# A change to a kernel

A Trainium2 kernel in Tile. Each change is traced through the code before it is run; then its result is given, and at the end why.

## The inputs

From the reference program:

~~~python
D_MODEL = 1024
BATCH = 1
SEQ = 1024
DEPTH = 2
PLE_DIM = 256
HEAD_DIM = 64
DA_HEADS = 4
DA_V = 2 * HEAD_DIM
DA_QK = DA_HEADS * 2 * HEAD_DIM
DA_WIDTH = DA_HEADS * DA_V
MLA_HEADS = 8
MLA_NOPE = 64
MLA_ROPE = 32
MLA_V = 64
MLA_Q_RANK = 256
MLA_KV_RANK = 128
MLA_WIDTH = MLA_HEADS * MLA_V
SW_HEADS = 8
SW_KV_HEADS = 2
SW_GROUP = SW_HEADS // SW_KV_HEADS
SW_WINDOW = 128
SW_WIDTH = SW_HEADS * HEAD_DIM
N_BRANCHES = 3
REL_BUCKETS = 32
REL_MAX_DIST = 128
BIAS_HEADS = DA_HEADS + SW_HEADS
Q_BLOCK = 128
ROPE_THETA = 10000.0
EPS = 1e-6
NEG = -1e30
IN_SIZES = (DA_QK, DA_QK, DA_WIDTH, DA_WIDTH,
            MLA_Q_RANK, MLA_KV_RANK, MLA_ROPE, MLA_WIDTH,
            SW_HEADS * HEAD_DIM, SW_KV_HEADS * HEAD_DIM, SW_KV_HEADS * HEAD_DIM, SW_WIDTH,
            N_BRANCHES * D_MODEL)
IN_TOTAL = sum(IN_SIZES)
kernel_name = "hybrid_diffattn_mla_swa_gated_merge"
_drawn_inputs = setup_inputs
def setup_inputs(seed: int = 0) -> dict:
    key = jax.random.key(seed)
    ks = jax.random.split(key, 24)
    f32 = jnp.float32
    def nrm(k, shape, scale):
        return jax.random.normal(k, shape, f32) * scale
    def gain(k, shape):
        return 1.0 + 0.05 * jax.random.normal(k, shape, f32)
    start = jax.random.randint(ks[2], (BATCH, 1), 0, 4096, dtype=jnp.int32)
    positions = start + jnp.arange(SEQ, dtype=jnp.int32)[None, :]
    return {
        "x": nrm(ks[0], (BATCH, SEQ, D_MODEL), 1.0),
        "p": nrm(ks[1], (DEPTH, BATCH, SEQ, PLE_DIM), 1.0),
        "positions": positions,
        "rel_bias": nrm(ks[3], (REL_BUCKETS, BIAS_HEADS), 0.3),
        "norm_pre": gain(ks[4], (DEPTH, D_MODEL)),
        "norm_post": gain(ks[5], (DEPTH, D_MODEL)),
        "w_in": nrm(ks[6], (DEPTH, D_MODEL, IN_TOTAL), D_MODEL ** -0.5),
        "da_lambda": nrm(ks[7], (DEPTH, 4, HEAD_DIM), 0.1),
        "da_subln": gain(ks[8], (DEPTH, DA_V)),
        "mla_q_norm": gain(ks[9], (DEPTH, MLA_Q_RANK)),
        "mla_w_qb": nrm(ks[10], (DEPTH, MLA_Q_RANK, MLA_HEADS * (MLA_NOPE + MLA_ROPE)), MLA_Q_RANK ** -0.5),
        "mla_kv_norm": gain(ks[11], (DEPTH, MLA_KV_RANK)),
        "mla_w_kvb": nrm(ks[12], (DEPTH, MLA_KV_RANK, MLA_HEADS * (MLA_NOPE + MLA_V)), MLA_KV_RANK ** -0.5),
        "sw_sinks": nrm(ks[13], (DEPTH, SW_HEADS), 0.5),
        "w_br_a": nrm(ks[14], (DEPTH, DA_WIDTH, D_MODEL), DA_WIDTH ** -0.5),
        "w_br_b": nrm(ks[15], (DEPTH, MLA_WIDTH, D_MODEL), MLA_WIDTH ** -0.5),
        "w_br_c": nrm(ks[16], (DEPTH, SW_WIDTH, D_MODEL), SW_WIDTH ** -0.5),
        "w_out": nrm(ks[17], (DEPTH, D_MODEL, D_MODEL), D_MODEL ** -0.5),
        "w_ple_gate": nrm(ks[18], (DEPTH, D_MODEL, D_MODEL), D_MODEL ** -0.5),
        "w_ple_proj": nrm(ks[19], (DEPTH, PLE_DIM, D_MODEL), PLE_DIM ** -0.5),
    }
def setup_inputs(seed=0):
    import zlib
    import numpy as np
    out = dict(_drawn_inputs(seed))
    spreads = {}
    factors = {'mla_q_norm': 6.614, 'mla_kv_norm': 3.902, 'sw_sinks': 8.0}
    for name, (base, spread) in spreads.items():
        noise = np.random.default_rng([zlib.crc32(name.encode()), seed]).standard_normal(out[name].shape)
        drawn = base * np.exp(spread * noise) if base else spread * noise
        out[name] = __import__('jax').numpy.asarray(drawn.astype(out[name].dtype))
    for name, factor in factors.items():
        out[name] = (out[name] * factor).astype(out[name].dtype)
    return out
~~~

## The kernel

This version passes the check below. Parts that the changes do not touch are left out, as marked.

~~~python
import math
from contextlib import ExitStack
import numpy as np
import concourse.bacc as _bacc
import concourse.bass as bass
import concourse.tile as tile
from concourse import mybir
from concourse.bass_utils import run_bass_kernel_spmd
F32 = mybir.dt.float32
F32R = mybir.dt.float32r
I32 = mybir.dt.int32
AF = mybir.ActivationFunctionType
ALU = mybir.AluOpType
AX = mybir.AxisListType
P = 128
S = 1024
D = 1024
DEPTH = 2
KT = D // P
# ... lines 20 to 22 left out
FILL = (3, 2, 2, 1, 1, 5, 3)
BANKS = dict(mm=3, av=1, sc=2, tr=2)
OFF = dict(aq=0, ak=512, av=1024, az=1536, bq=2048, bkv=2304, bkr=2432, bz=2464,
           cq=2976, ck=3488, cv=3616, cz=3744, g=4256)
# ... lines 27 to 47 left out
class Builder:
    def __init__(self, tc, ctx, io):
        self.tc, self.nc, self.ctx, self.io = tc, tc.nc, ctx, io
        self.n = 0
    def uid(self, s):
        self.n += 1
        return f"{s}_{self.n}"
# ... lines 55 to 57 left out
    def copy(self, eng, out, in_, scale=None):
# ... lines 59 to 70 left out
    def split(self, H, L, src, he="a", le="v", scale=None):
        nc = self.nc
        self.copy(he, H, src, scale)
        h = H.bitcast(F32)
        if scale is None:
            (nc.vector if le == "v" else nc.gpsimd).tensor_tensor(L, src, h, ALU.subtract)
        else:
            nc.vector.scalar_tensor_tensor(L, src, scale, h, ALU.mult, ALU.subtract)
    def keep(self, ins):
        return self.tc.keep_in_program_order(ins)
    def mm(self, ps, terms):
        n = len(terms)
        for i, (w, x) in enumerate(terms):
            self.nc.tensor.matmul(ps, w, x, start=i == 0, stop=i == n - 1)
    def setup(self):
        nc, io = self.nc, self.io
        cp = self.pool("const")
        self.cp = cp
        self.big = self.pool("big")
# ... lines 90 to 124 left out
        self.ps = self.pool("psum", space=bass.MemoryType.PSUM)
        self.dr = self.pool("dram", space=bass.MemoryType.DRAM)
        self.xT_d = self.dr.tile([D, S], F32, name="xT_d")
        self.o_d = {(l, b): self.dr.tile([512, S], F32, name=f"o_d{l}{b}")
                    for l in range(DEPTH) for b in "abc"}
        self.g_d = self.dr.tile([3 * D, S], F32, name="g_d")
        self.z_d = {(l, b): self.dr.tile([512, S], F32, name=f"z_d{l}{b}")
# ... lines 132 to 136 left out
        self.vecs = [{"pre": pre[l]} for l in range(DEPTH)]
    def setup_vecs(self):
        nc, io, cp = self.nc, self.io, self.cp
# ... lines 140 to 150 left out
    def setup_lambda(self, tp):
        nc, io = self.nc, self.io
        for l in range(DEPTH):
# ... lines 154 to 160 left out
            sm = tp.tile([P, 2], F32, tag="sm", name=f"sm{l}")
# ... lines 162 to 168 left out
            sub = self.cp.tile([P, 1], F32, name=f"sub{l}")
# ... lines 170 to 240 left out
    def load_raw(self, src, pool=None, bufs=2, tag="w"):
        kt, n = src.shape[0] // P, src.shape[1]
        raw = (pool or self.w).tile([P, kt, n], F32, tag=tag + "r", bufs=bufs, name=self.uid("wr"))
        self.nc.sync.dma_start(raw, src.rearrange("(k p) n -> p k n", p=P))
        return raw
    def load_w(self, src, arr=None, le="v", pool=None, bufs=2, tag="w"):
        pool = pool or self.w
        kt, n = src.shape[0] // P, src.shape[1]
        raw = self.W0.pop(0) if self.W0 else self.load_raw(src, pool, bufs, tag)
        if arr is not None:
            return arr(raw)
        H = pool.tile([P, kt, n], F32R, tag=tag + "H", bufs=bufs, name=self.uid("wH"))
        L = pool.tile([P, kt, n], F32R, tag=tag + "L", bufs=bufs, name=self.uid("wL"))
        with self.tc.high_priority():
            self.split(H, L, raw, he="a", le=le)
        return H, L
    def psum(self, tag):
        return self.ps.tile([P, 512], F32, tag=tag, bufs=BANKS[tag],
                            name=self.uid(tag))
# ... lines 260 to 270 left out
    def unit(self, W, kts, rhs, evac, c0=0, halves=(0, 1), m=P, tag="mm"):
        H, L = W
        for hf in halves:
            ps = self.psum(tag)
            yield from self.group(ps[:m], kts, lambda kt: (H[:, kt, c0:c0 + m], L[:, kt, c0:c0 + m]),
                                  lambda kt: rhs[hf][kt])
            with self.tc.high_priority():
                evac(hf, ps)
            yield
    def big_tiles(self):
        return [[tuple(self.big.tile([P, 512], F32R, tag="big", bufs=32, name=self.uid("big"))
# ... lines 282 to 284 left out
    def later(self, *gens, front=False):
        gens = list(gens)
        if front:
            i = 1 if self.fillers and self.fillers[0] is self.started else 0
            self.fillers[i:i] = gens
        else:
            self.fillers += gens
        return gens
    def fill(self, n):
        while n > 0 and self.fillers:
            self.started = self.fillers[0]
            try:
                next(self.fillers[0])
                n -= 1
            except StopIteration:
                self.fillers.pop(0)
    def drain(self, *gens):
        if self.fillers and self.fillers[0] is self.started and self.started not in gens:
            gens = (self.started, *gens)
        for g in gens:
            for _ in g:
                pass
            if g in self.fillers:
                self.fillers.remove(g)
    @staticmethod
    def by_halves(*units):
        for hf in range(2):
            for u in units:
                for _ in range(5):
                    next(u)
        for u in units:
            next(u, None)
    def weave(self, gen, n):
        for _ in gen:
            self.fill(n)
    def sq_add(self, pool, st, src, eng="g"):
        nc = self.nc
        if st is None:
            acc = pool.tile([P, 512], F32, tag="acc", bufs=2, name=self.uid("acc"))
            nc.scalar.activation(acc, src, AF.Square)
            return acc
        sq = pool.tile([P, 512], F32, tag="sq", bufs=2, name=self.uid("sq"))
        nc.scalar.activation(sq, src, AF.Square)
        (nc.gpsimd if eng == "g" else nc.vector).tensor_tensor(st, st, sq, ALU.add)
        return st
    def rstd(self, pool, acc, n):
        nc = self.nc
        ps = self.psum("tr")
# ... lines 333 to 335 left out
        st = pool.tile([P, 4], F32, tag="rs", bufs=2, name=self.uid("rs"))
        nc.scalar.activation(st, ps[:, 0:4], AF.Sqrt, bias=self.eps, scale=1.0 / n)
        nc.vector.reciprocal(st, st)
        dg = pool.tile([P, 4, P], F32, tag="dg", bufs=1, name=self.uid("dg"))
        rs = self.psum("tr")
        for t in range(4):
            nc.vector.tensor_scalar(dg[:, t], self.ident, st[:, t:t + 1], None, ALU.mult)
# ... lines 343 to 345 left out
    def norm_split(self, pool, x, w, rs, H, L, he="a", le="v"):
# ... lines 347 to 349 left out
        self.split(H, L, m, he, le)
    def entry(self):
        nc = self.nc
        w = self.vecs[0]["pre"]
        self.hT = self.big_tiles()
        pl = self.pe
        for hf in range(2):
            xs = self.x0[hf * 4:hf * 4 + 4]
            for x in xs:
                sq = pl.tile([P, D], F32, tag="xsq", bufs=1, name=self.uid("xsq"))
                st = pl.tile([P, 2], F32, tag="xst", bufs=4, name=self.uid("xst"))
                nc.scalar.activation(sq, x, AF.Square, accum_out=st[:, 0:1])
                nc.scalar.activation(st[:, 0:1], st[:, 0:1], AF.Sqrt, bias=self.eps, scale=1.0 / D)
                nc.vector.reciprocal(st[:, 1:2], st[:, 0:1])
                nc.vector.tensor_scalar(x, x, st[:, 1:2], None, ALU.mult)
            for kt in range(KT):
                ps = self.psum("sc" if kt % 2 else "tr")
# ... lines 367 to 369 left out
                H, L = self.hT[hf][kt]
                wk = w[:, kt:kt + 1]
                nc.scalar.activation(H, ps, AF.Copy, scale=wk)
                nc.vector.scalar_tensor_tensor(L, ps, wk, H.bitcast(F32), ALU.mult, ALU.subtract)
    def z_unit(self, l, b, j):
        W = self.load_w(self.win(l, OFF[b + "z"] + j * P))
        def evac(hf, ps):
            st = self.zp.tile([P, 512], F32, tag="zs", bufs=2, name=self.uid("zs"))
            self.copy("a", st, ps)
            self.nc.sync.dma_start(
                self.z_d[l, b][j * P:(j + 1) * P, hf * 512:(hf + 1) * 512], st)
        yield from self.unit(W, KT, self.hT, evac)
    def g_unit(self, l, bi, j):
        W = self.load_w(self.win(l, OFF["g"] + bi * D + j * P))
        def evac(hf, ps):
            st = self.zp.tile([P, 512], F32, tag="zs", bufs=2, name=self.uid("zs"))
            self.copy("a", st, ps)
# ... lines 387 to 407 stand in the diff
        def evac(hf, ps):
            vT = pool.tile([P, 512], F32, tag="vT", bufs=1, name=self.uid("vT"))
            self.copy("a", vT, ps)
            tr = self.psum("tr")
            for t in range(4):
                self.nc.tensor.transpose(tr[:, t * P:(t + 1) * P], vT[:, t * P:(t + 1) * P], self.ident)
            put(hf, tr.rearrange("p (t d) -> p t d", t=4))
        yield from self.unit(W, KT, self.hT, evac)
    def put_rows(self, pool, l, b, R):
        n = R.shape[1]
        tr = self.psum("tr")
        self.nc.tensor.transpose(tr[:n, 0:P], R, self.ident)
# ... lines 420 to 422 left out
    def wt_tiles(self, pool, bufs=2):
        return tuple(pool.tile([P, 512], F32R, tag=t, bufs=bufs, name=self.uid(t)) for t in ("wtH", "wtL"))
    def diag_tiles(self, pool):
        self.diag = [tuple(pool.tile([P, 512], F32R, name=self.uid("wd")) for _ in range(2))
                     for _ in range(2)]
# ... lines 428 to 430 left out
    def sw(self, l):
        nc = self.nc
        with ExitStack() as ctx:
            pl = self.pool("sw", ctx)
            sink = pl.tile([P, 8], F32, name=self.uid("sink"))
            nc.gpsimd.dma_start(sink, self.io["sw_sinks"][l:l + 1, :].to_broadcast([P, 8]))
            bias = pl.tile([P, 8, 256], F32, name=self.uid("swb"))
            nc.gpsimd.dma_start(bias, self.bias_ap(4, 8))
            pe = self.pool("swe", ctx, side="right")
            kA = [pe.tile([P, S], F32R, name=self.uid("kA")) for _ in range(2)]
            qs = [pe.tile([P, S], F32R, name=self.uid("q")) for _ in range(2)]
            kB = [pl.tile([P, S], F32R, name=self.uid("kB")) for _ in range(2)]
            qs += [pl.tile([P, S], F32R, name=self.uid("q")) for _ in range(6)]
            Vp = pl.tile([P, 2, 2, 4, P], F32R, name=self.uid("Vp"))
            self.sums = pl.tile([P, 8, 8], F32, name=self.uid("sums"))
            R = pl.tile([P, 8, 8], F32, name=self.uid("R"))
            def put(hf, tr):
# ... lines 448 to 459 stand in the diff
                    self.drain(*rest)
                    if not l:
                        self.setup_vecs()
                        self.setup_lambda(pl)
                        self.setup_trig(pl)
                for i in range(8):
                    t = self.sw_tile(l, pl, g, i, bias, sink, qs, kA[g], kB[g], Vp)
                    next(t)
                    self.fill(FILL[0])
                    if late:
                        next(late, None)
                    late = t
            self.fill(FILL[0])
            next(late, None)
            nc.vector.reciprocal(R, self.sums)
            self.put_rows(pl, l, "c", R.rearrange("p h i -> p (h i)"))
            self.fill(FILL[5])
    def sw_tile(self, l, pl, g, i, bias, sink, qs, kA, kB, Vp):
        nc = self.nc
        v = self.vecs[l]
        k0 = 0 if i else P
# ... lines 481 to 492 stand in the diff
            pss.append(ps)
        sk = sink[:, g * 4:g * 4 + 4]
        st = pl.tile([P, 3, 4], F32, tag="st", bufs=4, name=self.uid("st"))
        nm, sm, es = st[:, 0], st[:, 1], st[:, 2]
        nc.vector.tensor_tensor(mx, mx, sk, ALU.max)
        nc.vector.tensor_scalar(nm, mx, -1.0, None, ALU.mult)
        nc.vector.tensor_tensor(es, sk, mx, ALU.subtract)
        nc.scalar.activation(es, es, AF.Exp)
        e = pl.tile([P, 4, 256], F32, tag="e", bufs=3, name=self.uid("e"))
        for h in range(4):
            nc.scalar.activation(e[:, h, k0:], pss[h // 2][:, h % 2, k0:], AF.Exp,
                                 bias=nm[:, h:h + 1], accum_out=sm[:, h:h + 1])
        nc.vector.tensor_tensor(self.sums[:, g * 4:g * 4 + 4, i], sm, es, ALU.add)
        yield
        terms = []
        for kk in range(nk):
            tr = self.psum("tr")
            for h in range(4):
                self.nc.tensor.transpose(tr[:, h * P:(h + 1) * P], e[:, h, k0 + kk * P:k0 + (kk + 1) * P],
                                    self.ident)
            H, L = self.wt_tiles(pl, 3)
            self.split(H, L, tr)
# ... lines 515 to 517 left out
        av = self.psum("sc" if i % 2 else "av")
        self.mm(av, terms)
        o = self.fold_halves(pl, av, 512)
        nc.sync.dma_start(
            self.o_d[l, "c"][g * 256:(g + 1) * 256, i * P:(i + 1) * P].rearrange("(h d) q -> d h q", d=64),
            o.rearrange("p (h q) -> p h q", h=4))
    def fold_halves(self, pl, av, n):
        lo = self.zp.tile([64, n], F32, tag="o", bufs=2, name=self.uid("lo"))
        self.copy("a", lo, av[64:128, :n])
        self.nc.vector.tensor_tensor(lo, av[0:64, :n], lo, ALU.add)
        return lo
# ... lines 529 to 538 left out
    def rows(self, pl, n, terms, near, sums):
        nc = self.nc
        ch = self.chunks(n)
        st = pl.tile([P, 2], F32, tag="st", bufs=8, name=self.uid("st"))
        pss = []
        for c, (k0, w) in enumerate(ch):
            ps = self.psum("sc")
            self.mm(ps[:, :w], [(q, k[:, k0:k0 + w]) for q, k in terms])
            near(ps, k0, w)
            nc.vector.tensor_reduce(st[:, c:c + 1], ps[:, :w], AX.X, ALU.max, negate=len(ch) == 1)
            pss.append(ps)
        if len(ch) == 2:
            nc.vector.tensor_reduce(st[:, 0:1], st[:, 0:2], AX.X, ALU.max, negate=True)
        e = pl.tile([P, S], F32, tag="e", bufs=4, name=self.uid("e"))
        for c, (k0, w) in enumerate(ch):
# ... lines 554 to 559 stand in the diff
        av = self.av = self.psum("av")
        self.square_sums(av)
        def add(last):
            for i, (w, x) in enumerate(terms):
                self.nc.tensor.matmul(av[:, 0:256], w, x, start=self.first and not i,
                            stop=last and i == len(terms) - 1)
            self.first = self.first and not terms
            terms.clear()
        self.first = True
        for kp in range(b + 1):
            tr = self.psum("tr")
            if kp == b:
                self.diag.reverse()
            H, L = self.diag[0] if kp == b else self.wt_tiles(pl)
# ... lines 574 to 580 left out
            self.split(H[:, z:], L[:, z:], tr[:, z:])
# ... lines 582 to 585 left out
            yield
# ... lines 587 to 594 left out
            self.squares = None
    def da(self, l):
        nc = self.nc
        v = self.vecs[l]
        with ExitStack() as ctx:
            pl = self.pool("da", ctx)
            bias = pl.tile([P, 4, 256], F32, name=self.uid("dab"))
            nc.sync.dma_start(bias, self.bias_ap(0, 4))
            heads = []
            self.diag_tiles(pl)
            s0 = pl.tile([P, 4, 8], F32, name=self.uid("s0"))
            ms = pl.tile([P, 4, 8], F32, name=self.uid("ms"))
# ... lines 607 to 622 stand in the diff
                self.weave(g, 1)
            late = iter(())
            for h in range(4):
                nxt = []
                for b in range(4):
                    late = self.da_block(l, pl, h, b, heads[h], bias, late)
                    if not b and h < 3:
                        nxt = self.later(*prep(h + 1), front=True)
                self.drain(*nxt)
            self.weave(late, FILL[1])
            self.square_sums(self.psum("av"))
            f = lambda t: t.rearrange("p h i -> p (h i)")
# ... lines 635 to 638 left out
            nc.scalar.activation(ms, ms, AF.Sqrt, bias=self.eps, scale=1.0 / P)
            nc.vector.reciprocal(ms, ms)
            nc.vector.tensor_tensor(ms, ms, s0, ALU.mult)
            self.put_rows(pl, l, "a", ms)
            self.fill(FILL[6])
    def da_block(self, l, pl, h, b, t, bias, late):
        nc = self.nc
        nlam = self.vecs[l]["nlam"]
        ws = []
        for i in (2 * b, 2 * b + 1):
            n = (i + 1) * P
            es = []
            def near(ps, k0, w):
                a = max(n - 256, k0)
                if a < k0 + w:
# ... lines 654 to 666 stand in the diff
                nc.vector.tensor_tensor(s0, sm[:, 0:1], sm[:, 1:2], ALU.add)
                nc.vector.tensor_tensor(sm[:, 2:3], sm[:, 2:3], sm[:, 3:4], ALU.add)
            else:
                nc.gpsimd.tensor_copy(s0, sm[:, 0:1])
            nc.vector.reciprocal(sm[:, 4:5], sm[:, 2:3])
            nc.vector.scalar_tensor_tensor(sm[:, 5:6], sm[:, 4:5], nlam, s0, ALU.mult, ALU.mult)
            nc.vector.scalar_tensor_tensor(
                e0[:, :n], e1[:, :n], sm[:, 5:6], e0[:, :n], ALU.mult, ALU.add)
            ws.append(e0)
            next(late, None)
            self.fill(FILL[1])
        self.weave(late, FILL[2])
        def vterms(kt, H, L):
            return [(t["VH"][:, kt], H), (t["VH"][:, kt], L), (t["VL"][:, kt], H)]
        def rest():
            yield from self.weighted(pl, ws, b, vterms)
# ... lines 683 to 688 left out
            nc.sync.dma_start(self.o_d[l, "a"][h * P:(h + 1) * P, b * 256:(b + 1) * 256], o)
        return rest()
    def mla(self, l):
        nc, io = self.nc, self.io
        v = self.vecs[l]
        with ExitStack() as ctx:
            pl = self.pool("mla", ctx)
            kH = [pl.tile([P, S], F32R, name=self.uid("kH")) for _ in range(2)]
            kL = [pl.tile([P, S], F32R, name=self.uid("kL")) for _ in range(2)]
            cq = [[tuple(pl.tile([P, 512], F32R, name=self.uid("cq")) for _ in range(2))
                   for _ in range(2)] for _ in range(2)]
            ckv = [[tuple(pl.tile([P, 512], F32R, name=self.uid("ckv")) for _ in range(2))]
                   for _ in range(2)]
            tq = pl.tile([P, S], F32, name=self.uid("tq"))
# ... lines 703 to 706 left out
            with ExitStack() as c2:
                self.mla_entry(l, self.pool("mlan", c2), kH, kL, cq, ckv)
# ... lines 709 to 711 left out
            sums = pl.tile([P, 8, 8, 2], F32, name=self.uid("sums"))
            nc.gpsimd.memset(sums, 0.0)
            self.sums = sums
            def prep(h):
                def arr(raw):
                    H = self.w.tile([P, 2, P], F32R, tag="wH", bufs=2, name=self.uid("wH"))
                    L = self.w.tile([P, 2, P], F32R, tag="wL", bufs=2, name=self.uid("wL"))
                    with self.tc.high_priority():
                        for d0, s0, n in ((0, 0, 96), (96, 80, 16), (112, 64, 16)):
                            self.split(H[:, :, d0:d0 + n], L[:, :, d0:d0 + n], raw[:, :, s0:s0 + n])
                    return H, L
                W = self.load_w(io["mla_w_qb"][l][:, h * 96:(h + 1) * 96], arr)
                qH, qL = (pq.tile([P, S], F32R, tag=t, bufs=2, name=self.uid(t)) for t in ("qH", "qL"))
                def evac_q(hf, ps):
                    sl = slice(hf * 512, hf * 512 + 512)
                    m = pq.tile([P, 512], F32, tag="m", bufs=1, name=self.uid("m"))
                    nc.vector.tensor_tensor(m, ps, tq[:, sl], ALU.mult)
                    self.split(qH[:, sl], qL[:, sl], m)
                yield from self.unit(W, 2, cq, evac_q)
                heads.setdefault(h, {})["q"] = qH, qL
            def prep_kv(h):
                u = h % 2
                vp = pl.tile([P, 8, P], F32R, tag="vp", bufs=2, name=self.uid("vp"))
                def evac_kv(hf, ps):
                    sl = slice(hf * 512, hf * 512 + 512)
                    vT = pl.tile([P, 512], F32, tag="vT", name=self.uid("vT"))
                    self.copy("a", vT, ps)
                    self.split(kH[u][0:64, sl], kL[u][0:64, sl], vT[0:64], le="g")
                    tr = self.psum("tr")
# ... lines 741 to 743 left out
                    t4 = slice(hf * 4, hf * 4 + 4)
                    self.split(vp[:, t4, 0:64], vp[:, t4, 64:128],
                               tr[:, 0:256].rearrange("p (t d) -> p t d", t=4))
                W = self.load_w(io["mla_w_kvb"][l][:, h * P:(h + 1) * P])
                yield from self.unit(W, 1, ckv, evac_kv)
                heads.setdefault(h, {}).update(k=(kH[u], kL[u]), vp=vp)
            self.weave(prep(0), 2)
            self.weave(prep_kv(0), 2)
            late = iter(())
            for h in range(8):
                nxt = []
                for b in range(4):
                    late = self.mla_block(l, pl, h, b, late=late, **heads[h])
                    if b == 1 and h < 7:
                        nxt += self.later(prep(h + 1), front=True)
                    if b == 2 and h < 7:
                        nxt += self.later(prep_kv(h + 1), front=True)
                self.drain(*nxt)
            self.weave(late, FILL[3])
            R = pl.tile([P, 8, 8], F32, name=self.uid("R"))
            nc.vector.tensor_tensor(R, sums[:, :, :, 0], sums[:, :, :, 1], ALU.add)
            nc.vector.reciprocal(R, R)
            self.put_rows(pl, l, "b", R.rearrange("p h i -> p (h i)"))
    def mla_entry(self, l, p2, kH, kL, cq, ckv):
        nc = self.nc
        v = self.vecs[l]
        N = 416
        WH = p2.tile([P, KT, N], F32R, name=self.uid("WH"))
        WL = p2.tile([P, KT, N], F32R, name=self.uid("WL"))
        for c in range(4):
            sl = slice(2 * c, 2 * c + 2)
            raw = self.w.tile([P, 2, N], F32, tag="wr", bufs=2, name=self.uid("wr"))
            nc.sync.dma_start(
                raw, self.io["w_in"][l][c * 256:(c + 1) * 256, OFF["bq"]:OFF["bq"] + N]
                .rearrange("(k p) n -> p k n", p=P))
            self.split(WH[:, sl], WL[:, sl], raw)
        for hf in range(2):
            raws = []
            st = p2.tile([P, 2, 4], F32, tag="st", bufs=2, name=self.uid("st"))
            for t in range(4):
                ps = self.psum("mm")
                sl = slice(t * P, (t + 1) * P)
                self.weave(self.group(ps[:, :N], KT,
                                      lambda kt: tuple(x[:, sl] for x in self.hT[hf][kt]),
                                      lambda kt: (WH[:, kt], WL[:, kt])), 1)
                r = p2.tile([P, 512], F32, tag="raw", bufs=5, name=self.uid("raw"))
                nc.vector.tensor_copy(r[:, :N], ps[:, :N])
                sq = p2.tile([P, 256], F32, tag="sq", bufs=2, name=self.uid("sq"))
                nc.scalar.activation(sq, ps[:, 0:256], AF.Square, accum_out=st[:, 0, t:t + 1])
                nc.scalar.activation(sq[:, 0:P], ps[:, 256:384], AF.Square, accum_out=st[:, 1, t:t + 1])
# ... lines 794 to 803 left out
                raws.append(r)
            for a, n in ((0, 256.0), (1, 128.0)):
                nc.scalar.activation(st[:, a], st[:, a], AF.Sqrt, bias=self.eps, scale=1.0 / n)
            nc.vector.reciprocal(st, st)
            for t in range(4):
                for a, sl in ((0, slice(0, 256)), (1, slice(256, 384))):
                    nc.vector.tensor_scalar(raws[t][:, sl], raws[t][:, sl], st[:, a, t:t + 1], None, ALU.mult)
            for j in range(4):
                tr = self.psum("tr")
                for t in range(4):
                    self.nc.tensor.transpose(tr[:, t * P:(t + 1) * P], raws[t][:, j * P:(j + 1) * P], self.ident)
                if j < 3:
                    H, L = cq[hf][j] if j < 2 else ckv[hf][0]
                    w = v["qn"][:, j:j + 1] if j < 2 else v["kvn"]
                    nc.scalar.activation(H, tr, AF.Copy, scale=w)
                    nc.vector.scalar_tensor_tensor(L, tr, w, H.bitcast(F32), ALU.mult, ALU.subtract)
                else:
                    sl = slice(hf * 512, hf * 512 + 512)
                    for u in range(2):
                        self.split(kH[u][64:128, sl], kL[u][64:128, sl], tr[64:128])
    def mla_block(self, l, pl, h, b, q, k, vp, late):
        nc = self.nc
        ws = []
        for i in (2 * b, 2 * b + 1):
            n = (i + 1) * P
            def near(ps, k0, w):
                if k0 + w == n:
                    nc.vector.tensor_tensor(ps[:, w - P:w], ps[:, w - P:w], self.cmask, ALU.add)
            qH, qL = (x[:, i * P:(i + 1) * P] for x in q)
            ws.append(self.rows(pl, n, [(qH, k[0]), (qH, k[1]), (qL, k[0])], near,
                                self.sums[:, h, i]))
            next(late, None)
            self.fill(FILL[3])
        self.weave(late, FILL[4])
        def vterms(kt, H, L):
            return [(vp[:, kt], H), (vp[:, kt], L)]
        def rest():
            yield from self.weighted(pl, ws, b, vterms)
            o = self.fold_halves(pl, self.av, 256)
            nc.sync.dma_start(self.o_d[l, "b"][h * 64:(h + 1) * 64, b * 256:(b + 1) * 256], o)
# ... lines 844 to 904 stand in the diff
                            nc.vector.tensor_tensor(yy, ps, sh, ALU.mult)
                            return
                        nc.vector.tensor_tensor(sh, ps, sh, ALU.mult)
                        if b == "b":
                            nc.gpsimd.tensor_tensor(yy, sh, yy, ALU.add)
                        else:
                            nc.vector.tensor_tensor(yy, sh, yy, ALU.add)
# ... lines 912 to 949 stand in the diff
        with ExitStack() as ctx:
            pl = self.pool("tail", ctx)
            pT = [[tuple(pl.tile([P, 512], F32R, name=self.uid("pT")) for _ in range(2))
                   for _ in range(2)] for _ in range(2)]
            def load_p(hf):
                pt = pl.tile([P, 4, PLE], F32, tag="pt", name=self.uid("pt"))
                nc.sync.dma_start(
                    pt, io["p"][l, 0, hf * 512:(hf + 1) * 512, :].rearrange("(t p) d -> p t d", p=P))
                for kt in range(2):
                    tr = self.psum("tr")
                    for t in range(4):
                        self.nc.tensor.transpose(tr[:, t * P:(t + 1) * P], pt[:, t, kt * P:(kt + 1) * P],
                                            self.ident)
                    self.split(*pT[hf][kt], tr)
            xn = [[pl.tile([P, 512], F32, name=self.uid("xn")) for _ in range(KT)] for _ in range(2)]
# ... lines 965 to 967 left out
            for hf in range(2):
                acc, xs = None, []
                if not l:
                    for t in range(4):
                        x = px.tile([P, D], F32, tag="x", bufs=4, name=self.uid("x"))
                        r0 = (hf * 4 + t) * P
                        nc.sync.dma_start(x, io["x"][0, r0:r0 + P, :])
                        xs.append(x)
                for j in range(KT):
                    W = self.load_w(io["w_out"][l][:, j * P:(j + 1) * P], le="v")
                    def evac(h_, ps):
                        nonlocal acc
                        nc.vector.tensor_copy(xn[hf][j], ps)
                        acc = self.sq_add(pl, acc, ps, "v" if j == KT - 1 else "g")
                    self.drain(self.unit(W, KT, self.yT, evac, halves=(hf,)))
                    if j == KT - 1:
                        load_p(hf)
                rs = self.rstd(pl, acc, D)
                for j in range(KT):
# ... lines 987 to 990 left out
                    else:
                        xo = self.psum("tr")
# ... lines 993 to 998 left out
                    self.split(*xnT[hf][j], x, le="g")
            c2.close()
# ... lines 1001 to 1004 left out
            def put_out(hf, j):
                for t in range(4):
                    tr = self.psum("tr")
# ... lines 1008 to 1013 left out
                    nc.sync.dma_start(io["out"][r0:r0 + P, j * P:(j + 4) * P], ot)
                    yield
            for hf in range(2):
                acc = None
                for j in range(KT):
                    if j % 4 == 0:
                        Wp = self.load_w(io["w_ple_proj"][l][:, j * P:(j + 4) * P], pool=pl, tag="p", bufs=1)
                    W = self.load_w(io["w_ple_gate"][l][:, j * P:(j + 1) * P], le="v")
                    x = xn[hf][j]
                    sg = pl.tile([P, 512], F32, tag="sg", bufs=2, name=self.uid("sg"))
                    def evac_p(h_, ps):
                        self.pp = ps
                    def evac_g(h_, ps):
                        nc.scalar.activation(sg, ps, AF.Sigmoid)
                    self.drain(self.unit(W, KT, xnT, evac_g, halves=(hf,)))
                    for _ in done:
                        pass
                    self.drain(self.unit(Wp, 2, pT, evac_p, c0=(j % 4) * P, halves=(hf,), tag="sc"))
                    end = j == KT - 1
                    nc.vector.tensor_tensor(sg, sg, self.pp, ALU.mult)
                    (nc.vector if end else nc.gpsimd).tensor_tensor(x, x, sg, ALU.add)
# ... lines 1035 to 1039 left out
                if not last:
                    rs = self.rstd(pl, acc, D)
                    for kt in range(KT):
                        self.norm_split(pl, xn[hf][kt], self.vecs[l + 1]["pre"][:, kt:kt + 1], rs,
                                        *self.hT[hf][kt], le="g" if kt % 2 else "v")
            for _ in done:
                pass
    def build(self):
        self.setup()
        self.fillers, self.started, self.squares = [], None, None
# ... lines 1050 to 1053 left out
        for l in range(DEPTH):
# ... lines 1055 to 1059 left out
            if self.fillers:
                self.drain(self.fillers[0])
            self.drain(*zs)
# ... lines 1063 to 1070 left out
def kernel(**inputs):
# ... lines 1072 to 1074 left out
    io = {n: nc.dram_tensor(n, a.shape, mybir.dt.from_np(a.dtype), kind="ExternalInput").ap()
          for n, a in arrays.items()}
    io["out"] = nc.dram_tensor("out_0_dram", (S, D), F32, kind="ExternalOutput").ap()
# ... lines 1078 to 1081 left out
~~~

## The check

Each version is built for the chip and then run in the instruction-level simulator with its race detector on. The run must end, and the outputs must be finite and agree with the reference within bounds. A version can fail by a data race, a semaphore race, a deadlock, NaN or inf, wrong values, a read of memory that it has not written, or a refusal by the build. The simulator fills memory that was never written with NaN and refuses most reads of bytes that still belong to an earlier tile. Tile gives a tile its slot at its first write; tiles of one tag take their slots in the order in which the code first writes them, while other ready work may be reordered; a deadlock over slots is found when the kernel is built.

## Change 1, to the kernel above

~~~diff
--- before.py
+++ after.py
@@ -387,21 +387,24 @@
             r0 = bi * D + j * P
             self.nc.sync.dma_start(self.g_d[r0:r0 + P, hf * 512:(hf + 1) * 512], st)
         yield from self.unit(W, KT, self.hT, evac)
-    def stack_q(self, pool, l, c, tiles):
+    def stack_q(self, pool, l, c, tiles, flip=(0, 1)):
         W = self.load_w(self.win(l, c))
         def evac(hf, ps):
             sl = slice(hf * 512, hf * 512 + 512)
             for m in range(2):
-                self.split(tiles[m][0:64, sl], tiles[m][64:128, sl], ps[m * 64:m * 64 + 64], scale=0.125)
+                a, b = (slice(x * 64, x * 64 + 64) for x in (flip[m], 1 - flip[m]))
+                self.split(tiles[m][a, sl], tiles[m][b, sl], ps[m * 64:m * 64 + 64], scale=0.125)
         yield from self.unit(W, KT, self.hT, evac)
-    def stack_k(self, pool, l, c, tiles, swapped):
+    def stack_k(self, pool, l, c, tiles, low, both=False):
         W = self.load_w(self.win(l, c))
         def evac(hf, ps):
             sl = slice(hf * 512, hf * 512 + 512)
             for m in range(2):
-                self.split(tiles[m][0:64, sl], tiles[m][64:128, sl], ps[m * 64:m * 64 + 64])
-                self.nc.sync.dma_start(swapped[m][0:64, sl].bitcast(F32), tiles[m][64:128, sl].bitcast(F32))
-                self.nc.sync.dma_start(swapped[m][64:128, sl].bitcast(F32), tiles[m][0:64, sl].bitcast(F32))
+                a, b = slice(m * 64, m * 64 + 64), slice(64 - m * 64, 128 - m * 64)
+                lo = low[m] if both else low
+                self.split(tiles[m][a, sl], lo[a, sl], ps[a])
+                for t in (tiles[m], lo) if both else (tiles[m],):
+                    self.nc.sync.dma_start(t[b, sl].bitcast(F32), t[a, sl].bitcast(F32))
         yield from self.unit(W, KT, self.hT, evac)
     def v_unit(self, pool, l, c, put):
         W = self.load_w(self.win(l, c))
@@ -448,12 +451,12 @@
                 for g in range(2):
                     self.split(Vp[:, g, hf, :, 0:64], Vp[:, g, hf, :, 64:128],
                                tr[:, :, g * 64:(g + 1) * 64])
-            self.by_halves(self.stack_k(pl, l, OFF["ck"], kA, kB),
-                           self.stack_q(pl, l, OFF["cq"], qs[0:2]))
-            self.drain(self.stack_q(pl, l, OFF["cq"] + P, qs[2:4]))
+            self.by_halves(self.stack_k(pl, l, OFF["ck"], kA, kB, both=True),
+                           self.stack_q(pl, l, OFF["cq"], qs[0:2], (0, 0)))
+            self.drain(self.stack_q(pl, l, OFF["cq"] + P, qs[2:4], (1, 1)))
             self.drain(self.v_unit(pl, l, OFF["cv"], put))
-            rest = self.later(self.stack_q(pl, l, OFF["cq"] + 2 * P, qs[4:6]),
-                              self.stack_q(pl, l, OFF["cq"] + 3 * P, qs[6:8]), front=True)
+            rest = self.later(self.stack_q(pl, l, OFF["cq"] + 2 * P, qs[4:6], (0, 0)),
+                              self.stack_q(pl, l, OFF["cq"] + 3 * P, qs[6:8], (1, 1)), front=True)
             late = None
             for g in range(2):
                 if g == 1:
@@ -481,12 +484,14 @@
         w = 256 - k0
         nk = w // P
         pss, mx = [], pl.tile([P, 4], F32, tag="mx", bufs=4, name=self.uid("mx"))
+        pair = [self.psum("sc").rearrange("p (h k) -> p h k", h=2) for c in range(2)]
+        sl = slice((i - 1) * P + k0, (i + 1) * P)
+        for hh in range(2):
+            self.two([pair[c][:, hh, k0:] for c in range(2)],
+                     [qs[g * 4 + c * 2 + hh][:, i * P:(i + 1) * P] for c in range(2)],
+                     [kA[:, sl]] * 2, kB[:, sl])
         for c in range(2):
-            ps = self.psum("sc").rearrange("p (h k) -> p h k", h=2)
-            for hh in range(2):
-                q = qs[g * 4 + c * 2 + hh][:, i * P:(i + 1) * P]
-                sl = slice((i - 1) * P + k0, (i + 1) * P)
-                self.mm(ps[:, hh, k0:], [(q, kA[:, sl]), (q, kB[:, sl])])
+            ps = pair[c]
             h0 = g * 4 + c * 2
             nc.vector.tensor_tensor(ps[:, :, k0:], ps[:, :, k0:], bias[:, h0:h0 + 2, k0:], ALU.add)
             nc.vector.tensor_reduce(mx[:, 2 * c:2 * c + 2], ps[:, :, k0:], AX.X, ALU.max)
@@ -554,6 +559,44 @@
             nc.scalar.activation(e[:, k0:k0 + w], pss[c][:, :w], AF.Exp, bias=st[:, 0:1],
                                  accum_out=sums[:, c:c + 1])
         return e
+    def two(self, pss, qs, ks, low, at=(0, 1)):
+        nc = self.nc
+        for ps, q, k in zip(pss, qs, ks):
+            nc.tensor.matmul(ps, q, k, start=True, stop=False)
+        for ps, q, m in zip(pss, qs, at):
+            a = slice(m * 64, m * 64 + 64)
+            nc.tensor.matmul(ps, q[a], low[a], start=False, stop=True)
+    def two_rows(self, pl, n, qs, kA, kL, near, sums):
+        nc = self.nc
+        ch = [(0, n)]
+        if n > 512:
+            b = max(n - 512, 256)
+            ch = [(0, n - b), (n - b, b)]
+        w = ch[0][1]
+        pss = [[self.psum("sc")] for _ in range(2)]
+        sts = [pl.tile([P, 2], F32, tag="st", bufs=8, name=self.uid("st")) for _ in range(2)]
+        self.two([p[0][:, :w] for p in pss], qs, [x[:, :w] for x in kA], kL[:, :w])
+        for m in range(2):
+            near(pss[m][0], 0, w)
+            nc.vector.tensor_reduce(sts[m][:, 0:1], pss[m][0][:, :w], AX.X, ALU.max, negate=len(ch) == 1)
+        for m in range(2):
+            st = sts[m]
+            if len(ch) == 2:
+                k0, w1 = ch[1]
+                ps = self.psum("mm")
+                a = slice(m * 64, m * 64 + 64)
+                self.mm(ps[:, :w1], [(qs[m], kA[m][:, k0:n]), (qs[m][a], kL[a, k0:n])])
+                near(ps, k0, w1)
+                nc.vector.tensor_reduce(st[:, 1:2], ps[:, :w1], AX.X, ALU.max)
+                nc.vector.tensor_reduce(st[:, 0:1], st[:, 0:2], AX.X, ALU.max, negate=True)
+                pss[m].append(ps)
+            e = pl.tile([P, S], F32, tag="e", bufs=4, name=self.uid("e"))
+            for c, (k0, w) in enumerate(ch):
+                nc.scalar.activation(e[:, k0:k0 + w], pss[m][c][:, :w], AF.Exp, bias=st[:, 0:1],
+                                     accum_out=sums[m][:, c:c + 1])
+            pss[m], ps, out = None, None, [e]
+            del e
+            yield out.pop()
     def weighted(self, pl, ws, b, vterms):
         nc = self.nc
         terms = []
@@ -607,16 +650,17 @@
             self.s0, self.ms = s0, ms
             def prep(h):
                 t = {}
-                for nm in ("q", "kA", "kB"):
+                for nm in ("q", "kA"):
                     t[nm] = [pl.tile([P, S], F32R, tag=f"{nm}{m}", bufs=2, name=self.uid(nm))
                              for m in range(2)]
+                t["kL"] = pl.tile([P, S], F32R, tag="kL", bufs=2, name=self.uid("kL"))
                 for nm in ("VH", "VL"):
                     t[nm] = pl.tile([P, 8, P], F32R, tag=nm, bufs=2, name=self.uid(nm))
                 def put(hf, tr):
                     sl = slice(hf * 4, hf * 4 + 4)
                     self.split(t["VH"][:, sl], t["VL"][:, sl], tr)
                 heads.append(t)
-                return (self.stack_k(pl, l, OFF["ak"] + h * P, t["kA"], t["kB"]),
+                return (self.stack_k(pl, l, OFF["ak"] + h * P, t["kA"], t["kL"]),
                         self.stack_q(pl, l, OFF["aq"] + h * P, t["q"]),
                         self.v_unit(pl, l, OFF["av"] + h * P, put))
             for g in prep(0):
@@ -654,13 +698,13 @@
                     nc.vector.tensor_tensor(ps[:, a - k0:w], ps[:, a - k0:w],
                                             bias[:, h, a - n + 256:k0 + w - n + 256], ALU.add)
             sm = pl.tile([P, 6], F32, tag="sm", bufs=4, name=self.uid("sm"))
-            for m in range(2):
-                q = t["q"][m][:, i * P:(i + 1) * P]
-                es.append(self.rows(pl, n, [(q, t["kA"][m]), (q, t["kB"][m])], near,
-                                    sm[:, 2 * m:2 * m + 2]))
-                if not m:
-                    next(late, None)
-                    self.fill(FILL[2])
+            two = self.two_rows(pl, n, [x[:, i * P:(i + 1) * P] for x in t["q"]], t["kA"], t["kL"],
+                                near, [sm[:, 0:2], sm[:, 2:4]])
+            es.append(next(two))
+            next(late, None)
+            self.fill(FILL[2])
+            es.append(next(two))
+            two.close()
             e0, e1 = es
             s0 = self.s0[:, h, i:i + 1]
             if n > 512:
@@ -844,61 +888,31 @@
         return rest()
     def merge(self, l):
         nc, io = self.nc, self.io
+        v = self.vecs[l]
         with ExitStack() as ctx:
             pl = self.pool("merge", ctx)
             y = [[pl.tile([P, 512], F32, name=self.uid("y")) for _ in range(KT)] for _ in range(2)]
-            og, begun = {}, []
-            order = [(b, hf, j) for b in "abc" for hf in range(2) for j in range(4)]
-            blocks = [(b, j) for b in "abc" for j in range(0, KT, 2)]
-            def tiles(b):
+            while self.fillers:
+                self.drain(self.fillers[0])
+            for bi, b in enumerate("abc"):
                 if b == "b":
-                    og[b] = [[tuple(self.big.tile([P, 512], F32R, tag="big", bufs=32, name=self.uid("og"))
-                                    for _ in range(2)) for _ in range(4)] for _ in range(2)]
+                    og = [[tuple(self.big.tile([P, 512], F32R, tag="big", bufs=32, name=self.uid("og"))
+                                 for _ in range(2)) for _ in range(4)] for _ in range(2)]
                 else:
-                    og[b] = [[tuple(pl.tile([P, 512], F32R, tag=t, bufs=8, name=self.uid(t))
-                                    for t in ("oH", "oL")) for _ in range(4)] for _ in range(2)]
-            def begin():
-                if order:
-                    begun.append(self.gated(l, pl, *order.pop(0), og, tiles))
-                    next(begun[-1])
-            def finish(n):
-                for _ in range(n):
-                    if begun:
-                        for _ in begun.pop(0):
-                            pass
-                    begin()
-            def load():
-                if blocks:
-                    b, j = blocks.pop(0)
-                    return self.load_raw(io["w_br_" + b][l][:, j * P:(j + 2) * P])
-            def split(raw):
-                if raw is None:
-                    return
-                W = tuple(self.w.tile([P, 4, 256], F32R, tag=t, bufs=2, name=self.uid(t)) for t in ("wH", "wL"))
-                with self.tc.high_priority():
-                    self.split(*W, raw)
-                return W
-            finish(2)
-            n = len(self.fillers)
-            for k in range(n):
-                finish(8 * (k + 1) // n - 8 * k // n)
-                if k == n - 1:
-                    next(self.fillers[0])
-                    raw = load()
-                self.drain(self.fillers[0])
-            W = split(raw)
-            for bi, b in enumerate("abc"):
+                    og = [[tuple(pl.tile([P, 512], F32R, tag=t, bufs=8, name=self.uid(t))
+                                 for t in ("oH", "oL")) for _ in range(4)] for _ in range(2)]
+                for hf in range(2):
+                    for j in range(4):
+                        self.gated(l, pl, b, hf, j, og[hf][j])
                 if b == "c":
                     self.yT = self.big_tiles()
                 for j in range(KT):
+                    if j % 2 == 0:
+                        W = self.load_w(io["w_br_" + b][l][:, j * P:(j + 2) * P])
                     r0 = bi * D + j * P
                     s = pl.tile([P, S], F32, tag="sig", bufs=4, name=self.uid("sig"))
                     nc.sync.dma_start(s, self.g_d[r0:r0 + P, :])
                     nc.scalar.activation(s, s, AF.Sigmoid)
-                    if j % 2 == 0:
-                        raw = load()
-                    else:
-                        nxt = split(raw)
                     def evac(hf, ps):
                         yy, sh = y[hf][j], s[:, hf * 512:(hf + 1) * 512]
                         if b == "a":
@@ -912,38 +926,29 @@
                             self.split(*self.yT[hf][j], yy)
                     for hf in range(2):
                         tag = ("mm", "sc", "mm", "tr", "mm", "sc", "tr")[(16 * bi + 2 * j + hf) % 7]
-                        self.drain(self.unit(W, 4, og[b], evac, c0=(j % 2) * P, halves=(hf,), tag=tag))
-                    if j % 2:
-                        W = nxt
-                    finish((2, 1, 1, 1, 1, 1, 1, 0)[j])
-    def gated(self, l, pl, b, hf, j, og, tiles):
+                        self.drain(self.unit(W, 4, og, evac, c0=(j % 2) * P, halves=(hf,), tag=tag))
+    def gated(self, l, pl, b, hf, j, out):
         nc = self.nc
         src = (slice(j * P, (j + 1) * P), slice(hf * 512, (hf + 1) * 512))
-        o, z, rb, sg = (pl.tile([P, 512], F32, tag=t, bufs=3, name=self.uid(t))
-                        for t in ("o", "z", "rb", "sg"))
+        o = pl.tile([P, 512], F32, tag="o", bufs=3, name=self.uid("o"))
+        z = pl.tile([P, 512], F32, tag="z", bufs=3, name=self.uid("z"))
+        nc.sync.dma_start(o, self.o_d[l, b][src])
+        nc.sync.dma_start(z, self.z_d[l, b][src])
+        rb = pl.tile([P, 512], F32, tag="rb", bufs=3, name=self.uid("rb"))
         rd, ns = self.r_d[l, b], 1 if b == "a" else 2
-        nc.sync.dma_start(o, self.o_d[l, b][src])
         for a in range(ns):
             nc.sync.dma_start(
                 rb[a * P // ns:(a + 1) * P // ns],
                 rd[j * ns + a:j * ns + a + 1, src[1]].to_broadcast([P // ns, 512]))
-        nc.sync.dma_start(z, self.z_d[l, b][src])
+        sg = pl.tile([P, 512], F32, tag="sg", bufs=3, name=self.uid("sg"))
         nc.scalar.activation(sg, z, AF.Sigmoid)
-        if b != "c":
-            nc.gpsimd.tensor_tensor(z, sg, z, ALU.mult)
-        if b != "a":
+        nc.gpsimd.tensor_tensor(sg, sg, z, ALU.mult)
+        if b == "a":
+            nc.vector.scalar_tensor_tensor(o, o, self.vecs[l]["sub"], rb, ALU.mult, ALU.mult)
+        else:
             nc.gpsimd.tensor_tensor(o, o, rb, ALU.mult)
-        yield
-        if b not in og:
-            tiles(b)
-        if b == "a":
-            self.keep(nc.vector.scalar_tensor_tensor(o, o, self.vecs[l]["sub"], rb, ALU.mult, ALU.mult))
-            nc.vector.tensor_tensor(o, o, z, ALU.mult)
-        else:
-            self.keep(nc.vector.tensor_tensor(o, o, z, ALU.mult))
-            if b == "c":
-                nc.vector.tensor_tensor(o, o, sg, ALU.mult)
-        self.split(*og[b][hf][j], o)
+        nc.vector.tensor_tensor(o, o, sg, ALU.mult)
+        self.split(*out, o)
     def tail(self, l):
         nc, io = self.nc, self.io
         v = self.vecs[l]
~~~

### Trace

1. Hunks in diff order.
- `stack_q` gains `flip`, which picks the half of the query tile that holds H.
- `stack_k` takes `low` and `both`. It splits at the key's own half and copies halves by DMA inside one tile.
- `sw` passes `both=True` and the flips (0,0), (1,1).
- `sw_tile` takes both "sc" tiles first and calls `two`.
- `two` and `two_rows` are new. They use "sc", "mm", "st", "e" and 64-row matmuls.
- `prep` in `da` swaps two `kB` tiles for one `kL`; `da_block` calls `two_rows`.
- `merge` drains all fillers first, uses a local `og` per branch and calls `load_w`; `gated` is a plain function.

2. Do the DA layouts agree?
- Queries with flip (0,1): for m=0, a=0:64 and b=64:128, so q0 = (H,L). For m=1, flip[1]=1, so a=64:128, b=0:64 and q1 = (L,H).
- Keys: m=0 writes H to kA[0][0:64] and L to kL[0:64], then `dma_start(t[b, sl]..., t[a, sl]...)` fills kA[0][64:128]. m=1 has a=64:128, b=0:64.
- Both kA tiles are (H,H), and kL holds L of k0 low and L of k1 high.
- The full matmul gives Hq·Hk + Lq·Hk in either order. `q[a]`, `low[a]` with at=(0,1) give Hq0·Lk0 on rows 0:64 and Hq1·Lk1 on rows 64:128.
- The old code also had the L·L term. It is a product of two rounding remainders, negligible beside what is kept. The score is right.

3. The same for `sw`.
- With `both`, kA[g] = (H,H) and kB[g] = (L,L), since the loop copies `(tiles[m], lo)`.
- Pair c=0, hh=0,1 reads qs[g*4+0] and qs[g*4+1], built with (0,0), H in 0:64. c=1 reads qs[g*4+2], qs[g*4+3], built with (1,1), H in 64:128.
- at=(0,1) takes those halves. For g=1, qs[4:6] and qs[6:8] carry the same flips, and `self.drain(*rest)` completes them before use.

4. Are the split operands legal? `scalar_tensor_tensor(L, src, scale, h...)` now has, for flip (1,1) and m=0, src in PSUM at partition 0, h in SBUF at 64 and L at 0. There is only one SBUF tensor input, so the hang rule in the Trainium skill's VectorE page (two SBUF inputs in different quadrants) does not apply, and only one input is PSUM. The old code already had src at 64 with h at 0. Each duplicating DMA reads bytes written by the split just above; both name the same tile, so the dependency is recorded.

5. PSUM bits in `two`. Are two open groups in one bank?
- In `sw_tile`, hh=0 opens columns 0:256 of pair[0] and of pair[1], two separate tiles and so two banks. Both groups close before hh=1 starts on columns 256:512.
- That start clears the bank's bits, not its data, and nothing more accumulates on the first half.
- At i=0, k0=128, w=128 and sl=0:128, so the unwritten 0:128 of each half is never read; every reader uses `k0:`.
- In `two_rows` the two first chunks have one "sc" tile each.

6. Row tiles. Two TensorE writes from different row tiles of one tiling mode must not meet unsynchronized in one bank and quadrant. The 64-row matmuls at rows 0 and 64 go to different tiles, hence different banks.
- The second chunk does a full matmul and then a 64-row one at `a` into one "mm" bank. The full matmul uses every row group, so the pair shares rows rather than sitting on disjoint row tiles, and matmuls complete in program order.
- On the way to hh=1, a full matmul into pair[0] lies between the row-64 write to pair[1] and the next full write there.
- The skill measures collisions for row tiles of one tiling mode; this case mixes a full tile with a half one. Nothing printed makes it fail, but it remains the least settled access.

7. Chunks in `two_rows`.
- n=128: one chunk; `near` adds bias[128:256] to columns 0:128.
- n=640: b=256, chunks (0,384) and (384,256). The first has a=384, not below 384, so no bias. The second has a=384, bias 0:256.
- n=896: b=384, chunks (0,512), (512,384). In the second a=640, columns 128:384, bias 0:256.
- n=1024: 512 and 512. No width passes a bank.
- Sums: two chunks exactly when n>512, the condition under which `da_block` adds sm[:,1] and sm[:,3]. For n≤512 those columns are neither written nor read.
- With two chunks the first reduce is not negated, and the reduce over `st[:, 0:2]` negates. With one chunk it negates directly. Both columns are written first.

8. Slots in `da`. "sc" has 2 and both are held from the start; m=1's stays held across the yield. What runs there is `next(late, None)` and `self.fill(FILL[2])`. `weighted` uses "av" and "tr", and the printed DA fillers use "mm" and "tr", so none of the printed ones asks for "sc".
- "mm" has 3: an open filler, m=0's chunk, m=1's chunk. m=0's ends at its exp, which precedes its yield.
- "e" has 4. The order of e writes against `late` is unchanged: first e, one `late` step, second e. Holding m=1's "sc" blocks neither "tr" nor "av".
- `pss[m], ps, out = None, None, [e]` leaves m=1's list entry intact, and the second `next(two)` reaches the second yield before `close`.

9. Slots in `sw`. Could `av = self.psum("sc" if i%2 else "av")` cycle with the pair? First-write order is pair(i) twice, av(i-1), pair(i+1) twice. The av needs one pair(i) bank released by an exp that depends on nothing in av. pair(i+1) needs av's fold, which is earlier. There is no cycle. Suspended frames kept `pss` alive in the old version too, while the next tile took "sc".

10. `merge`. Are the big slots ever demanded early? "big" has 32, filled by hT. All fillers drain before branch a, so every hT reader printed there precedes branch b's 16 `og` writes. yT's 32 are written in branch c's evacuations, after branch b's matmuls. oH/oL (8 each) for c are rewritten after a's eight units have read them. The loop `while self.fillers` ends, as `drain` removes each generator.

11. `load_w` at even j gives [P,4,256], the tile the removed code built under the same tags. Odd j keeps W with c0=128. `og[hf][j]` serves as rhs[hf][kt] for kts=4.

12. `gated` values. sg = sigmoid(z)·z. Branch a: o·sub·rb·sg; b and c: o·rb·sg. The old code gave the same products. The GpSimd operations touch SBUF only. rb gets 128 or 2×64 partitions before its read. The removed `keep` only constrained order; the data dependencies remain.

13. Space in `da`: four tiles of 4 KiB (kB, two buffers each) become two of kL, so it shrinks.

14. Weighing. No step ended in a fault. The riskiest new access is the 64-row matmul into a bank just written by a full one, closed as far as print allows by the mix of a full tile with a half one, which are not of one tiling mode, with the concurrent pair kept in separate tiles by `pss = [[self.psum("sc")] for _ in range(2)]`. The forecast is that the version should pass.

Verdict before the run: it passes the check (chance of passing: 85 in 100).

### Result

The version passed the check. It also gave the right result on a Trainium2 chip.

## Why change 1 passed

A near version deadlocked:

~~~text
DeadlockException: Deadlock detected!
Tile sc_477_2638 (needed by I-2639, InstMatmult from kernel.py::84) is waiting for a slot of tag 'sc' of pool 'psum_15' (bufs=2); all of that tag's slots are held by sc_473_2628, sc_474_2629.
Tile vT_537_2991 (needed by I-2992, InstTensorCopy from kernel.py::62) is waiting for a slot of tag 'vT' of pool 'da_370' (bufs=1); all of that tag's slots are held by vT_534_2957.
Tile kA_574_3163 (needed by I-3271, InstTensorCopy from kernel.py::62) is waiting for a slot of tag 'kA0' of pool 'da_370' (bufs=2); all of that tag's slots are held by kA_380_2022, kA_444_2506.
[cut]
~~~

From that version to this one (the hunks that bear on the fault; 3 others are left out):

~~~diff
--- before.py
+++ after.py
@@ -585,5 +584,5 @@
             if len(ch) == 2:
                 k0, w1 = ch[1]
-                ps = self.psum("sc")
+                ps = self.psum("mm")
                 a = slice(m * 64, m * 64 + 64)
                 self.mm(ps[:, :w1], [(qs[m], kA[m][:, k0:n]), (qs[m][a], kL[a, k0:n])])
~~~

Two DA maps now keep their scores open at once. `pss = [[self.psum("sc")] for _ in range(2)]` takes both slots, since `BANKS` gives `sc=2`. When `n > 512`, each map also needs a second chunk before its exp: the exp's bias is the reduce over `st[:, 0:2]`. The line that keeps this right is `ps = self.psum("mm")`.

The near version had `ps = self.psum("sc")` there. Its message says sc_477 waits while sc_473 and sc_474 hold every "sc" slot. The `uid` numbers match `two_rows`: 473 and 474 are the two first chunks, 475 and 476 fit the two "st" tiles, and 477 is map 0's second chunk: the message puts its matmul at line 84, in `mm`, which `two` does not call. Map 0's bank frees only after an exp that needs 477; map 1's exp is written later still. The waits on vT and kA0 likely follow behind.

With "mm" (3 slots) one open filler, map 0's chunk and map 1's chunk fit, and map 0's chunk ends at its exp before the yield. The old `rows` used "sc" for both chunks safely, because map 0's two banks were read out before map 1 began.

The rule comes from the code's slot counts and the message; the near version gave no program. The 3 other differing hunks are not printed, so nothing is said of them here.

The trace in hindsight. The forecast was right. Step 8 decided it: "sc" has 2, both held from the start, and "mm" covers a filler plus two chunks. It did not ask what a second chunk on "sc" would do, and step 14 ranked the 64-row matmul as riskiest instead of this slot count.

Step 10 is false in "a's eight units have read them": eight values of j times two halves make sixteen `unit` calls in a branch. Its conclusion stands.

Step 6 left open a full matmul followed by a 64-row one in one bank; the right result on a chip settles it for this kernel's run. Step 12's "only constrained order" rests on `keep_in_program_order`, whose body is not printed. Step 8 speaks of "printed" fillers, as some lines are left out.

To carry over. When a change keeps two score tiles open together, count the tag's slots for the largest `n`, including every tile that must be written before the first of them can be read out for the last time.
